# Attention pipeline: PSUM bank assignment of the probability transposes and value products, and the buffers that hold the transposed probabilities

A Trainium2 kernel in Tile, reviewed for correctness before it was run.

## The reference

~~~python
import math
import jax, jax.numpy as jnp
from jax import lax
import numpy as np
D_MODEL = 2048
BATCH = 1
SEQ = 256
DEPTH = 1
DEC_BATCH = 1
DEC_SEQ = 64
PAST_LEN = 512
CHUNK = 64
ATTN_WIDTH = 1024
SGU_WIDTH = 1024
HEAD_DIM = 64
N_HEADS = ATTN_WIDTH // HEAD_DIM
N_KV_HEADS = 2
GQA_GROUP = N_HEADS // N_KV_HEADS
WINDOW = 128
N_BAND = WINDOW // CHUNK
N_BUCKETS = 32
MAX_DISTANCE = 128
SGU_CHUNK = 128
SGU_GROUPS = 8
SGU_GROUP_CH = SGU_WIDTH // SGU_GROUPS
D_FF = 4 * D_MODEL
KV_WIDTH = N_KV_HEADS * HEAD_DIM
IN_WIDTH = ATTN_WIDTH + 2 * KV_WIDTH + 2 * SGU_WIDTH
EPS = 1e-6
NEG_INF = -1e30
kernel_name = 'hymba_swa_sink_gmlp_stream_step'
def rmsnorm(x, g):
    xf = x.astype(jnp.float32)
    y = xf * lax.rsqrt(jnp.mean(xf * xf, axis=-1, keepdims=True) + EPS)
    return (y * g.astype(jnp.float32)).astype(x.dtype)
def t5_bucket(n):
    half = N_BUCKETS // 2
    max_exact = half // 2
    offset = jnp.where(n < 0, half, 0)
    a = jnp.abs(n)
    af = jnp.maximum(a, 1).astype(jnp.float32)
    large = max_exact + (jnp.log(af / max_exact) / math.log(MAX_DISTANCE / max_exact)
                         * (half - max_exact)).astype(jnp.int32)
    large = jnp.minimum(large, half - 1)
    return offset + jnp.where(a < max_exact, a, large)
def rel_bias(table, q_pos, k_pos):
    n = q_pos[:, None] - k_pos[None, :]
    b = table[t5_bucket(n)].astype(jnp.float32)
    return jnp.transpose(b, (2, 0, 1)).reshape(N_KV_HEADS, GQA_GROUP, q_pos.shape[0], k_pos.shape[0])
def sink_attention(q, k, v, bias, sinks, valid=None):
    s = jnp.einsum('...qhgd,...khd->...hgqk', q, k).astype(jnp.float32) * (HEAD_DIM ** -0.5) + bias
    if valid is not None:
        s = jnp.where(valid, s, NEG_INF)
    sink = sinks.astype(jnp.float32)[..., None]
    m = jnp.maximum(jnp.max(s, axis=-1), sink)
    p = jnp.exp(s - m[..., None])
    w = p / (jnp.sum(p, axis=-1, keepdims=True) + jnp.exp(sink - m)[..., None])
    return jnp.einsum('...hgqk,...khd->...qhgd', w.astype(v.dtype), v)
def project(x, ln_g, w_in, q_g, k_g):
    lead = x.shape[:-1]
    z = rmsnorm(x, ln_g) @ w_in
    q = z[..., :ATTN_WIDTH].reshape(*lead, N_KV_HEADS, GQA_GROUP, HEAD_DIM)
    k = z[..., ATTN_WIDTH:ATTN_WIDTH + KV_WIDTH].reshape(*lead, N_KV_HEADS, HEAD_DIM)
    v = z[..., ATTN_WIDTH + KV_WIDTH:ATTN_WIDTH + 2 * KV_WIDTH].reshape(*lead, N_KV_HEADS, HEAD_DIM)
    zs = z[..., ATTN_WIDTH + 2 * KV_WIDTH:]
    return rmsnorm(q, q_g), rmsnorm(k, k_g), v, zs
def attn_prompt(q, k, v, table, sinks):
    b, s = q.shape[0], q.shape[1]
    n_c = s // CHUNK
    band = (N_BAND + 1) * CHUNK
    qc = q.reshape(b, n_c, CHUNK, N_KV_HEADS, GQA_GROUP, HEAD_DIM)
    pad = ((0, 0), (N_BAND * CHUNK, 0), (0, 0), (0, 0))
    kc = jnp.pad(k, pad).reshape(b, n_c + N_BAND, CHUNK, N_KV_HEADS, HEAD_DIM)
    vc = jnp.pad(v, pad).reshape(b, n_c + N_BAND, CHUNK, N_KV_HEADS, HEAD_DIM)
    kb = jnp.concatenate([kc[:, i:i + n_c] for i in range(N_BAND + 1)], axis=2)
    vb = jnp.concatenate([vc[:, i:i + n_c] for i in range(N_BAND + 1)], axis=2)
    bias = rel_bias(table, N_BAND * CHUNK + jnp.arange(CHUNK), jnp.arange(band))
    key_pos = jnp.arange(n_c)[:, None] * CHUNK + jnp.arange(band)[None, :] - N_BAND * CHUNK
    valid = (key_pos >= 0).reshape(n_c, 1, 1, 1, band)
    o = sink_attention(qc, kb, vb, bias, sinks, valid)
    return o.reshape(b, s, ATTN_WIDTH)
def attn_sample(q, k_all, v_all, table, sinks):
    b, t = q.shape[0], q.shape[1]
    n_k = k_all.shape[1]
    past = n_k - t
    bias = rel_bias(table, past + jnp.arange(t), jnp.arange(n_k))
    o = sink_attention(q, k_all, v_all, bias, sinks)
    return o.reshape(b, t, ATTN_WIDTH)
def sgu_inputs(zs, g):
    a = jax.nn.gelu(zs)
    return a[..., :SGU_WIDTH], rmsnorm(a[..., SGU_WIDTH:], g)
def sgu_mask(n):
    i = jnp.arange(n)
    return (i[None, :] // CHUNK) <= (i[:, None] // CHUNK)
def sgu_prompt(u, v, w_s, b_s):
    b, s = u.shape[0], u.shape[1]
    nb = s // SGU_CHUNK
    vb = v.reshape(b, nb, SGU_CHUNK, SGU_GROUPS, SGU_GROUP_CH)
    ws = jnp.where(sgu_mask(SGU_CHUNK)[None], w_s, 0)
    sp = jnp.einsum('gij,bnjgc->bnigc', ws, vb) + b_s.T[:, :, None]
    return u * sp.reshape(b, s, SGU_WIDTH)
def sgu_sample(u, v, w_s, b_s):
    b, t = u.shape[0], u.shape[1]
    ws = jnp.where(sgu_mask(t)[None], w_s[:, :t, :t], 0)
    sp = jnp.einsum('gij,bjgc->bigc', ws, v.reshape(b, t, SGU_GROUPS, SGU_GROUP_CH)) + b_s[:, :t].T[:, :, None]
    return u * sp.reshape(b, t, SGU_WIDTH)
def finish(x, attn_o, sgu_o, g_a, g_s, w_out, ln_ffn, w_up, w_down):
    mix = jnp.concatenate([rmsnorm(attn_o, g_a), rmsnorm(sgu_o, g_s)], axis=-1)
    x = x + mix @ w_out
    h = rmsnorm(x, ln_ffn)
    return x + jnp.square(jax.nn.relu(h @ w_up)) @ w_down
def setup_inputs(seed: int = 0) -> dict:
    key = jax.random.key(seed)
    ks = jax.random.split(key, 20)
    f32 = jnp.float32
    cache_len = min(WINDOW, PAST_LEN)
    def nrm(k, shape, scale):
        return jax.random.normal(k, shape, f32) * scale
    def gain(k, shape):
        return 1.0 + 0.05 * jax.random.normal(k, shape, f32)
    return {
        'x_prompt': nrm(ks[0], (BATCH, SEQ, D_MODEL), 1.0),
        'x_sample': nrm(ks[1], (DEC_BATCH, DEC_SEQ, D_MODEL), 1.0),
        'cache_attn_k': nrm(ks[2], (DEPTH, DEC_BATCH, cache_len, N_KV_HEADS, HEAD_DIM), 1.0),
        'cache_attn_v': nrm(ks[3], (DEPTH, DEC_BATCH, cache_len, N_KV_HEADS, HEAD_DIM), 1.0),
        'rel_bias_table': nrm(ks[4], (N_BUCKETS, N_HEADS), 0.5),
        'ln_mix_g': gain(ks[5], (DEPTH, D_MODEL)),
        'w_in': nrm(ks[6], (DEPTH, D_MODEL, IN_WIDTH), D_MODEL ** -0.5),
        'q_norm_g': gain(ks[7], (DEPTH, HEAD_DIM)),
        'k_norm_g': gain(ks[8], (DEPTH, HEAD_DIM)),
        'attn_sinks': nrm(ks[9], (DEPTH, N_KV_HEADS, GQA_GROUP), 0.5),
        'sgu_norm_g': gain(ks[10], (DEPTH, SGU_WIDTH)),
        'sgu_w': nrm(ks[11], (DEPTH, SGU_GROUPS, SGU_CHUNK, SGU_CHUNK), SGU_CHUNK ** -0.5),
        'sgu_b': 1.0 + 0.1 * jax.random.normal(ks[12], (DEPTH, SGU_GROUPS, SGU_CHUNK), f32),
        'out_norm_attn_g': gain(ks[13], (DEPTH, ATTN_WIDTH)),
        'out_norm_sgu_g': gain(ks[14], (DEPTH, SGU_WIDTH)),
        'w_out': nrm(ks[15], (DEPTH, ATTN_WIDTH + SGU_WIDTH, D_MODEL), (ATTN_WIDTH + SGU_WIDTH) ** -0.5),
        'ln_ffn_g': gain(ks[16], (DEPTH, D_MODEL)),
        'w_ffn_up': nrm(ks[17], (DEPTH, D_MODEL, D_FF), D_MODEL ** -0.5),
        'w_ffn_down': nrm(ks[18], (DEPTH, D_FF, D_MODEL), D_FF ** -0.5),
    }
def reference(x_prompt, x_sample, cache_attn_k, cache_attn_v, rel_bias_table, ln_mix_g, w_in,
              q_norm_g, k_norm_g, attn_sinks, sgu_norm_g, sgu_w, sgu_b, out_norm_attn_g,
              out_norm_sgu_g, w_out, ln_ffn_g, w_ffn_up, w_ffn_down):
    xp, xs = x_prompt, x_sample
    keep_p = min(WINDOW, xp.shape[1])
    kp_rows, vp_rows, ks_rows, vs_rows, sgu_rows = [], [], [], [], []
    for l in range(DEPTH):
        q, k, v, zs = project(xp, ln_mix_g[l], w_in[l], q_norm_g[l], k_norm_g[l])
        a_o = attn_prompt(q, k, v, rel_bias_table, attn_sinks[l])
        u, sv = sgu_inputs(zs, sgu_norm_g[l])
        s_o = sgu_prompt(u, sv, sgu_w[l], sgu_b[l])
        kp_rows.append(k[:, -keep_p:])
        vp_rows.append(v[:, -keep_p:])
        xp = finish(xp, a_o, s_o, out_norm_attn_g[l], out_norm_sgu_g[l], w_out[l],
                    ln_ffn_g[l], w_ffn_up[l], w_ffn_down[l])
        q, k, v, zs = project(xs, ln_mix_g[l], w_in[l], q_norm_g[l], k_norm_g[l])
        k_all = jnp.concatenate([cache_attn_k[l], k], axis=1)
        v_all = jnp.concatenate([cache_attn_v[l], v], axis=1)
        a_o = attn_sample(q, k_all, v_all, rel_bias_table, attn_sinks[l])
        u, sv = sgu_inputs(zs, sgu_norm_g[l])
        s_o = sgu_sample(u, sv, sgu_w[l], sgu_b[l])
        ks_rows.append(k)
        vs_rows.append(v)
        sgu_rows.append(sv)
        xs = finish(xs, a_o, s_o, out_norm_attn_g[l], out_norm_sgu_g[l], w_out[l],
                    ln_ffn_g[l], w_ffn_up[l], w_ffn_down[l])
    new_attn_k_prompt = jnp.stack(kp_rows)
    new_attn_v_prompt = jnp.stack(vp_rows)
    new_attn_k_sample = jnp.stack(ks_rows)
    new_attn_v_sample = jnp.stack(vs_rows)
    new_sgu_v_sample = jnp.stack(sgu_rows)
    return (xp, xs, new_attn_k_prompt, new_attn_v_prompt, new_attn_k_sample, new_attn_v_sample, new_sgu_v_sample)
_drawn_inputs = setup_inputs
def setup_inputs(seed=0):
    import zlib
    import numpy as np
    out = dict(_drawn_inputs(seed))
    spreads = {}
    factors = {'attn_sinks': 8.0}
    for name, (base, spread) in spreads.items():
        noise = np.random.default_rng([zlib.crc32(name.encode()), seed]).standard_normal(out[name].shape)
        drawn = base * np.exp(spread * noise) if base else spread * noise
        out[name] = __import__('jax').numpy.asarray(drawn.astype(out[name].dtype))
    for name, factor in factors.items():
        out[name] = (out[name] * factor).astype(out[name].dtype)
    return out
~~~

## The kernel before

This version failed with a data race:

~~~text
PsumBankConflict: PSUM bank conflict (core 0): PE WRITE(misc_1408) and the earlier PE WRITE(misc_1408) both use PSUM bank 7, partitions 0-31, and nothing orders them: the earlier instruction is PE instruction #759 and engine PE is only synchronized with PE instructions through #696. PSUM collision: two Tensor Engine matmuls from different row tiles (stationary operands at SBUF partitions 0 and 64, tiling mode 64x64) write the same PSUM bank quadrant (partitions 0-63 and 0-63) without ordering. The PE array runs different row tiles of one tiling mode concurrently; on trn2 this is NRT error 1004 (PSUM_COLLISION) at 4 or more fp32 columns per matmul and silently wrong sums at 1-2 columns. Order the two with a semaphore wait, or put them on different banks. (neuron-cc's scheduler fences such pairs, in a pass concourse does not run; Tile serializes the accesses to each PSUM bank.)
Prior Instruction I-1415 :  PE Matmult out=[dt.float32@misc_1408_set+256:[[512, 64], [1, 128]]] in=[dt.float32@kzv_439_set+2176:[[2432, 64], [1, 128]], dt.float32@kzv_439_set+1152:[[2432, 64], [1, 64]]] start_tensor_calc=False stop_tensor_calc=True tile_size=(64, 64) tile_position=(0, 0) 
Current Instruction I-1416 :  PE Matmult out=[dt.float32@misc_1408_set+384:[[512, 64], [1, 128]]] in=[dt.float32@kzv_439_set+157824:[[2432, 64], [1, 128]], dt.float32@kzv_439_set+156800:[[2432, 64], [1, 64]]] start_tensor_calc=False stop_tensor_calc=True tile_size=(64, 64) tile_position=(64, 0) 
~~~

~~~python
from contextlib import ExitStack, nullcontext
import concourse.bass as bass
import concourse.tile as tile
from concourse import mybir
from concourse._compat import with_exitstack
from concourse.masks import make_identity
F32 = mybir.dt.float32
F32R = mybir.dt.float32r
I32 = mybir.dt.int32
AF = mybir.ActivationFunctionType
ALU = mybir.AluOpType
AX = mybir.AxisListType
P = 128
T = 320
TP = 384
TT = [(0, 128), (128, 128), (256, 64)]
DM = 2048
KT = DM // P
DFF = 8192
FB = 16
EPS = 1e-6
GELU_A = 0.044715
GELU_S = 0.7978845608028654
HD = 64
@with_exitstack
def hymba_step_kernel(ctx: ExitStack, tc: tile.TileContext, i, o):
    nc = tc.nc
    const = ctx.enter_context(tc.tile_pool(name="const", bufs=1))
    actp = ctx.enter_context(tc.tile_pool(name="actp", bufs=2))
    wp = ctx.enter_context(tc.tile_pool(name="wp", bufs=3))
    sm = ctx.enter_context(tc.tile_pool(name="sm", bufs=2))
    phase1 = ExitStack()
    at = phase1.enter_context(tc.tile_pool(name="at", bufs=2))
    dram = ctx.enter_context(tc.tile_pool(name="dram", bufs=1, space=bass.MemoryType.DRAM))
    ps_acc = ctx.enter_context(tc.tile_pool(name="ps_acc", bufs=2, space=bass.MemoryType.PSUM))
    ps_sc = ctx.enter_context(tc.tile_pool(name="ps_sc", bufs=1, space=bass.MemoryType.PSUM))
    ps_m = ctx.enter_context(tc.tile_pool(name="ps_m", bufs=2, space=bass.MemoryType.PSUM))
    def misc():
        return ps_m.tile([P, 512], F32, name="misc", tag="misc")
    def score_bank(p, name="s_ps"):
        return ps_sc.tile([P, 512], F32, name=f"{name}{p}", tag=f"s{p}")
    def big(name):
        return actp.tile([P, KT, T], F32R, name=name, tag="A", bufs=2)
    def blk(name, shape, dt=F32):
        return actp.tile(shape, dt, name=name, tag="B", bufs=6)
    xv = i["xT"].rearrange("(kt p) t -> p kt t", p=P)
    xT = const.tile([P, KT, T], F32, name="xT")
    cols = const.tile([P, 58], F32, name="cols")
    g_mix, g_ffn = cols[:, 0:16], cols[:, 16:32]
    g_oa, g_os = cols[:, 32:40], cols[:, 40:48]
    g_q, g_k = cols[:, 48:49], cols[:, 49:50]
    g_sv = cols[:, 50:58]
    tab = const.tile([32, 16], F32, name="tab")
    oneh = sm.tile([32, 255], F32, name="oneh", tag="w1", bufs=3)
    nc.scalar.dma_start(out=cols, in_=i["cols"])
    idle = sm.tile([P, 256], F32, name="idle", tag="w1", bufs=3)
    nc.vector.memset(idle, 0.0)
    ident = const.tile([P, P], F32, name="ident")
    make_identity(nc, ident)
    nhalf = const.tile([P, 16], F32, name="nhalf")
    nc.vector.memset(nhalf, -0.5)
    warm = const.tile([P, 1], F32, name="warm")
    nc.scalar.activation(out=warm, in_=nhalf[:, 0:1], func=AF.Exp)
    warm_ps = misc()
    for _ in range(3):
        nc.tensor.matmul(out=warm_ps[:, 0:256], lhsT=idle[:, 0:128], rhs=idle[:, 0:256], start=True, stop=True)
    inv_1k = const.tile([P, 1], F32, name="inv_1k")
    nc.vector.memset(inv_1k, 1.0 / 1024)
    mean_dm = const.tile([P, P], F32R, name="mean_dm")
    nc.gpsimd.memset(mean_dm.bitcast(F32), 1.0 / DM)
    mean_1k = const.tile([P, P], F32R, name="mean_1k")
    nc.gpsimd.memset(mean_1k.bitcast(F32), 1.0 / 1024)
    mean_hd = const.tile([P, P], F32R, name="mean_hd")
    nc.gpsimd.memset(mean_hd.bitcast(F32), 0.0)
    for h in range(2):
        nc.gpsimd.memset(mean_hd[h * HD:(h + 1) * HD, h * HD:(h + 1) * HD].bitcast(F32), 1.0 / HD)
    hone = const.tile([P, 2], F32, name="hone")
    nc.vector.memset(hone, 0.0)
    nc.vector.memset(hone[0:HD, 0:1], 1.0)
    nc.vector.memset(hone[HD:P, 1:2], 1.0)
    loads, between, rests, steps, narrow, carry = [], [], [], [], [], []
    def load(out, in_):
        for o_, i_ in [(out, in_)] + [between.pop(0) for _ in range(min(4, len(between)))]:
            with tc.issue_after(loads[-1].ins) if loads else nullcontext():
                loads.append(nc.sync.dma_start(out=o_, in_=i_))
    def halves(raw, hi, lo, pinned=False):
        pin = tc.keep_in_program_order if pinned else lambda ins: ins
        return (pin(nc.scalar.activation(out=hi, in_=raw, func=AF.Copy)).ins,
                pin(nc.vector.tensor_tensor(out=lo, in0=raw, in1=hi.bitcast(F32), op=ALU.subtract)).ins)
    def w_tiles():
        return (wp.tile([P, 4, 256], F32R, name="w_hi", tag="w_hi", bufs=3),
                wp.tile([P, 4, 256], F32R, name="w_lo", tag="w_lo", bufs=3))
    def products(w, k0, nk, c0, ps, rh, rl, deep=None, between_pieces={}, halves_behind={}):
        wv = w.rearrange("(kt p) n -> p kt n", p=P)
        behind = carry.pop() if carry else None
        steps.clear()
        for a in range(0, nk, 4):
            raw = (deep or wp).tile([P, 4, 256], F32, name="w_raw", tag="w_raw")
            hi, lo = w_tiles()
            load(raw, wv[:, k0 + a:k0 + a + 4, c0:c0 + 256])
            with tc.issue_after(halves_behind[a // 4]()) if a // 4 in halves_behind else nullcontext():
                high, low = halves(raw, hi, lo)
            tail = isinstance(ps, list) and a + 4 == nk
            for k, g in [(k, g) for g in range(2) for k in range(4)] if tail else [(k, g) for k in range(4) for g in range(2)]:
                kk = a + k
                for x, (w_, r_) in enumerate(((hi, rh), (hi, rl), (lo, rh))):
                    out = ps[g][:, 0:T] if isinstance(ps, list) else ps[:, g, 0:T]
                    with tc.issue_after(behind) if behind else nullcontext():
                        mm = nc.tensor.matmul(out=out, lhsT=w_[:, k, g * P:(g + 1) * P], rhs=r_(kk),
                                              start=(kk == 0 and x == 0), stop=(kk == nk - 1 and x == 2))
            steps.append((high, low, mm.ins))
            if a // 4 in between_pieces:
                with tc.issue_after(mm.ins):
                    between_pieces[a // 4]()
                    behind = narrow[-1]
                if a + 4 == nk:
                    carry.append(behind)
    def sums(name):
        return sm.tile([P, T], F32, name=name, tag="ssq", bufs=2)
    def acc_tile():
        return ps_acc.tile([P, 2, 512], F32, name="acc", tag="acc")
    def product(w, k0, nk, c0, rh, rl, deep=None, apart=False, **kw):
        ps = [misc(), misc()] if apart else acc_tile()
        products(w, k0, nk, c0, ps, rh, rl, deep=deep, **kw)
        return ps
    def rstd_rows(sq, weight, eps):
        st = misc()
        for t in range(3):
            mm = nc.tensor.matmul(out=st[:, t:t + 1], lhsT=sq[:, t * P:(t + 1) * P], rhs=weight, start=True, stop=True)
        narrow.append(mm.ins)
        r = sm.tile([P, 3], F32, name="r_rows", tag="r_rows")
        nc.vector.tensor_scalar(out=r, in0=st[:, 0:3], scalar1=eps, scalar2=None, op0=ALU.add)
        rs = sm.tile([P, 3], F32, name="rs_rows", tag="rs_rows")
        nc.gpsimd.tensor_tensor(out=rs, in0=r, in1=nhalf[:, 0:3], op=ALU.pow)
        return rs
    def rstd(acc, mean, eps, out):
        hl = sm.tile([P, 2, T], F32R, name="n_hl", tag="w2", bufs=4)
        hi, lo = hl[:, 0], hl[:, 1]
        nc.scalar.activation(out=hi, in_=acc, func=AF.Copy)
        rests.append(nc.vector.tensor_tensor(out=lo, in0=acc, in1=hi.bitcast(F32), op=ALU.subtract).ins)
        ps = misc()
        nc.tensor.matmul(out=ps[:, 0:T], lhsT=mean, rhs=hi, start=True, stop=False)
        narrow.append(nc.tensor.matmul(out=ps[:, 0:T], lhsT=mean, rhs=lo, start=False, stop=True).ins)
        xt = sm.tile([P, 2, T], F32, name="n_xt", tag="w2", bufs=4)
        x, t = xt[:, 0], xt[:, 1]
        nc.vector.tensor_scalar(out=x, in0=ps[:, 0:T], scalar1=eps, scalar2=3e38, op0=ALU.add, op1=ALU.min)
        nc.vector.tensor_scalar(out=out.bitcast(I32), in0=x.bitcast(I32), scalar1=-0.5, scalar2=float(0x5F3759DF),
                                op0=ALU.mult, op1=ALU.add)
        for _ in range(3):
            nc.vector.tensor_tensor(out=t, in0=out, in1=out, op=ALU.mult)
            nc.vector.scalar_tensor_tensor(out=t, in0=t, scalar=-0.5, in1=x, op0=ALU.mult, op1=ALU.mult)
            nc.vector.scalar_tensor_tensor(out=out, in0=t, scalar=1.5, in1=out, op0=ALU.add, op1=ALU.mult)
        return out
    def spread(rs, out):
        bc = misc()
        for t, (t0, n) in enumerate(TT):
            mm = nc.tensor.matmul(out=bc[:, t0:t0 + n], lhsT=rs[:, t:t + 1].to_broadcast([P, P]),
                                  rhs=ident[:, 0:n], start=True, stop=True)
        narrow.append(mm.ins)
        nc.vector.tensor_copy(out=out, in_=bc[:, 0:T])
        return out
    def rstd_b(name):
        return sm.tile([P, T], F32, name=name, tag="rstd_b", bufs=2)
    def split(src, g, hi, lo, pinned=False):
        pin = tc.keep_in_program_order if pinned else lambda ins: ins
        pin(nc.scalar.activation(out=hi, in_=src, func=AF.Copy, scale=g))
        pin(nc.vector.scalar_tensor_tensor(out=lo, in0=src, scalar=g, in1=hi.bitcast(F32), op0=ALU.mult,
                                           op1=ALU.subtract))
    XH, XL = big("XH"), big("XL")
    xh, xl = (lambda k: XH[:, k]), (lambda k: XL[:, k])
    w_in = i["w_in"]
    qT = blk("qT", [P, 5, 8, 64])
    ao = blk("ao", [P, 8, T])
    kv_ps = acc_tile()
    q0_ps = [score_bank(g, "q0_ps") for g in range(2)]
    wv = w_in.rearrange("(kt p) n -> p kt n", p=P)
    for a, n in [(a, 1) for a in range(8)] + [(a, 2) for a in range(8, KT, 2)]:
        if a % 4 == 0:
            ahead = blk("w_first", [P, 2, 4, 256])
        raw = ahead[:, :, a % 4:a % 4 + n]
        load(xT[:, a:a + n], xv[:, a:a + n])
        for k in range(n if a else 0):
            load(raw[:, :, k], wv[:, a + k, 0:2048].rearrange("p (j c) -> p j c", j=2)[:, :, 0:256])
        for k in range(a, a + n):
            split(xT[:, k], g_mix[:, k:k + 1], XH[:, k], XL[:, k], pinned=True)
        hi, lo = [t.rearrange("p (j k) c -> p j k c", j=2)[:, :, 0:n] for t in w_tiles()]
        if a:
            high, low = halves(raw, hi, lo, pinned=True)
        else:
            for j in range(2):
                load(raw[:, j, 0], wv[:, 0, j * 1024:j * 1024 + 256])
                high, low = halves(raw[:, j, 0], hi[:, j, 0], lo[:, j, 0], pinned=True)
        for x, (w_, r_) in enumerate(((hi, xh), (hi, xl), (lo, xh))):
            for j, k, g in [(j, k, g) for j in range(2) for k in range(n) for g in range(2)]:
                ps = q0_ps[g] if j == 0 else kv_ps[:, g]
                mm = nc.tensor.matmul(out=ps[:, 0:T], lhsT=w_[:, j, k, g * P:(g + 1) * P], rhs=r_(a + k),
                                      start=(a + k == 0 and x == 0), stop=(a + k == KT - 1 and x == 2))
        steps.append((high, low, mm.ins))
        if a == 2:
            between.extend(((oneh, i["onehot"]), (tab, i["table"])))
        if a == 5:
            b_ps = misc()
            with tc.issue_after(mm.ins):
                nc.tensor.matmul(out=b_ps[0:16, 0:255], lhsT=tab, rhs=oneh, start=True, stop=True)
        if a == 7:
            b_row = sm.tile([16, 255], F32, name="b_row", tag="w1", bufs=3)
            with tc.issue_after(low):
                nc.vector.tensor_copy(out=b_row, in_=b_ps[0:16, 0:255])
            b_dram = dram.tile([16, 15, 255], F32, name="b_dram")
            nc.gpsimd.dma_start(out=b_dram, in_=b_row[:, None, :].to_broadcast([16, 15, 255]))
    kvx = blk("kvx", [P, 768])
    kn = kvx[:, 0:448]
    vT = kvx[:, 448:768]
    nc.sync.dma_start(out=kn[:, 256:384], in_=i["ckT"])
    kzv = blk("kzv", [P, 2432])
    kz = kzv[:, 0:896].rearrange("p (h k) -> p h k", h=2)
    vz = kzv[:, 896:1664].rearrange("p (x h d) -> p x h d", x=6, h=2)
    cv = i["cv"].rearrange("k (h d) -> k h d", h=2)
    between.append((vz[:, 5], cv))
    sinks = at.tile([P, 8], F32, name="sinks", bufs=1)
    nc.sync.dma_start(out=sinks, in_=i["sinks"])
    sgb = at.tile([P, 8, P], F32, name="sgb", bufs=1)
    wsT = at.tile([P, 8, P], F32, name="wsT", bufs=1)
    bias = at.tile([P, 2, 4, 192], F32, name="bias", bufs=1)
    HS = 15 * 255
    for hh in range(2):
        for p in range(2):
            for j in range(4):
                src = bass.AP(tensor=b_dram.tensor, offset=b_dram.offset + (4 * j + 2 * hh + p) * HS + 63,
                              ap=[[247, 8], [254, 8], [1, 192]])
                between.append((bias[hh * HD:(hh + 1) * HD, p, j], src))
    between.append((sgb.rearrange("p g i -> p (g i)"), i["sgu_b"].to_broadcast([P, 1024])))
    between.append((wsT, i["sgu_wT"]))
    ssq2 = sm.tile([P, 2, T], F32, name="ssq2", tag="w2", bufs=4)
    for k in range(0, KT, 2):
        sq = sm.tile([P, 2, T], F32, name="sq2", tag="w2", bufs=4) if k else ssq2
        with tc.issue_after(steps[min(8 + k // 2, 11)][0]):
            nc.scalar.activation(out=sq, in_=xT[:, k:k + 2], func=AF.Square)
        if k:
            nc.vector.tensor_tensor(out=ssq2, in0=ssq2, in1=sq, op=ALU.add)
    ssq = sums("ssq")
    nc.vector.tensor_tensor(out=ssq, in0=ssq2[:, 0], in1=ssq2[:, 1], op=ALU.add)
    kv = sm.tile([P, 2, T], F32, name="kv", tag="w2", bufs=4)
    with tc.issue_after(steps[-1][0]):
        nc.scalar.activation(out=kv, in_=kv_ps[:, :, 0:T], func=AF.Copy)
    rk, rx = rstd_b("rk"), rstd_b("rx")
    rq = at.tile([P, 4, 10], F32, name="rq", bufs=1)
    def evict_q(g, q_ps):
        qg = qT[:, :, 2 * g:2 * g + 2]
        rx_b = rx.rearrange("p (b t) -> p b t", b=5)
        if g == 0:
            for a in range(2):
                nc.vector.tensor_tensor(out=qg[:, :, a], in0=q_ps[a][:, 0:T].rearrange("p (b t) -> p b t", b=5),
                                        in1=rx_b, op=ALU.mult)
        else:
            nc.vector.tensor_tensor(out=qg.rearrange("p b a t -> p a b t"),
                                    in0=q_ps[:, :, 0:T].rearrange("p a (b t) -> p a b t", b=5),
                                    in1=rx_b[:, None].to_broadcast([P, 2, 5, 64]), op=ALU.mult)
        sq = sm.tile([P, 5, 2, 64], F32, name="qsq", tag="w2", bufs=4)
        nc.scalar.activation(out=sq, in_=qg, func=AF.Square)
        return sq
    def norm_q(g, sq):
        st = misc()
        for b in range(5):
            mm = nc.tensor.matmul(out=st[:, 2 * b:2 * b + 2], lhsT=sq[:, b].rearrange("p a t -> p (a t)"), rhs=hone,
                                  start=True, stop=True)
        narrow.append(mm.ins)
        r = at.tile([P, 10], F32, name="r_q", tag="r_q")
        nc.vector.tensor_scalar(out=r, in0=st[:, 0:10], scalar1=HD * EPS, scalar2=None, op0=ALU.add)
        nc.gpsimd.tensor_tensor(out=rq[:, g], in0=r, in1=nhalf[:, 0:10], op=ALU.pow)
    v0, v64, v128, v192, v256, vC = (vz[:, x] for x in range(6))
    def values(*xs):
        for x in xs:
            v, t0, twice = ((v0, 0, False), (v64, 64, False), (v128, 128, True), (v192, 192, True), (v256, 256, True))[x]
            vps = misc()
            for h in range(2 if twice else 1):
                if twice:
                    mm = nc.tensor.matmul(out=vps[h * HD:(h + 1) * HD, 0:P], lhsT=vT[:, t0:t0 + HD], rhs=ident,
                                          start=True, stop=True)
                else:
                    mm = nc.tensor.transpose(out=vps[:, 0:P], in_=vT[:, t0:t0 + P], identity=ident)
            narrow.append(mm.ins)
            nc.vector.tensor_copy(out=v, in_=vps[:, 0:P].rearrange("k (h d) -> k h d", h=2))
    q1_ps = product(w_in, 0, KT, 256, xh, xl, between_pieces={0: lambda: rstd(ssq, mean_dm, EPS, rx)},
                    halves_behind={2: lambda: rests[-1]})
    zk = kv[:, 0]
    nc.vector.tensor_tensor(out=zk, in0=zk, in1=rx, op=ALU.mult)
    nc.vector.tensor_tensor(out=vT, in0=kv[:, 1], in1=rx, op=ALU.mult)
    ksq = sums("ksq")
    nc.scalar.activation(out=ksq, in_=zk, func=AF.Square)
    q0_sq = evict_q(0, q0_ps)
    q1_sq = []
    def first_norms():
        rstd(ksq, mean_hd, EPS, rk)
        norm_q(0, q0_sq)
        q1_sq.append(evict_q(1, q1_ps))
    def keys():
        for dst, c in ((kn[:, 0:256], slice(0, 256)), (kn[:, 384:448], slice(256, 320))):
            nc.vector.scalar_tensor_tensor(out=dst, in0=zk[:, c], scalar=g_k, in1=rk[:, c], op0=ALU.mult, op1=ALU.mult)
        for h in range(2):
            hs = slice(h * HD, (h + 1) * HD)
            nc.vector.tensor_scalar(out=kz[hs, h], in0=kn[hs], scalar1=g_q[hs], scalar2=None, op0=ALU.mult)
        nc.gpsimd.dma_start(out=kz[HD:P, 0], in_=kz[0:HD, 0])
        nc.gpsimd.dma_start(out=kz[0:HD, 1], in_=kz[HD:P, 1])
        nc.gpsimd.dma_start(out=o["kpT"], in_=kn[:, 128:256])
        nc.gpsimd.dma_start(out=o["ksT"], in_=kn[:, 384:448])
        nc.gpsimd.dma_start(out=o["vpT"], in_=vT[:, 128:256])
        nc.gpsimd.dma_start(out=o["vsT"], in_=vT[:, 256:320])
        values(0, 1)
    q2_ps = product(w_in, 0, KT, 512, xh, xl,
                    between_pieces={0: first_norms, 1: lambda: norm_q(1, q1_sq[0]), 2: keys,
                                    3: lambda: values(2, 3)})
    q2_sq = evict_q(2, q2_ps)
    blocks = [
        (0, 0, 64, 128, v0, None),
        (64, 0, 128, 64, v0, None),
        (128, 0, 192, 0, v0, v128),
        (192, 64, 192, 0, v64, v192),
        (256, 256, 192, 0, vC, v256),
    ]
    sinks_pj = sinks.rearrange("x (p j) -> x p j", p=2)
    units = [(b, kv) for kv in range(2) for b in range(5)]
    probs = {}
    room = blk("vnat", [P, 2560])
    vnat = room[:, 0:2048].rearrange("p (t c) -> p t c", t=2)
    pts = [(kzv[:, 1664:2176], kzv[:, 2176:2432]),
           (room[:, 2048:2560], at.tile([P, 256], F32, name="pt1", bufs=1))]
    def scores(u):
        blk_, kv = units[u]
        q0, k0, nk, b0 = blocks[blk_][0:4]
        js = slice(2 * kv, 2 * kv + 2)
        s_ps = [score_bank(p) for p in range(2)]
        for j in range(2):
            a = 2 * (2 * kv + j)
            for p in range(2):
                hs = slice(p * HD, (p + 1) * HD)
                mm = nc.tensor.matmul(out=s_ps[p][:, j * nk:(j + 1) * nk],
                                      lhsT=qT[hs, blk_, a:a + 2].rearrange("p a t -> p (a t)"),
                                      rhs=kz[hs, kv, k0:k0 + nk], start=True, stop=True)
        narrow.append(mm.ins)
        s = at.tile([P, 2, 2, 192], F32, name="s", tag="s", bufs=3)
        if nk < P:
            nc.gpsimd.memset(s[:, :, :, nk:P], 0.0)
        for p in range(2):
            for j in range(2):
                c = 2 * blk_ + p
                nc.vector.scalar_tensor_tensor(out=s[:, p, j, 0:nk], in0=s_ps[p][:, j * nk:(j + 1) * nk],
                                               scalar=rq[:, 2 * kv + j, c:c + 1],
                                               in1=bias[:, p, 2 * kv + j, b0:b0 + nk], op0=ALU.mult, op1=ALU.add)
        m = at.tile([P, 2, 2], F32, name="m", tag="m")
        nc.vector.tensor_reduce(out=m, in_=s[:, :, :, 0:nk], axis=AX.X, op=ALU.max)
        sk = sinks_pj[:, :, js]
        nc.vector.tensor_tensor(out=m, in0=m, in1=sk, op=ALU.max)
        nm = at.tile([P, 2, 2], F32, name="nm", tag="nm")
        nc.vector.tensor_scalar(out=nm, in0=m, scalar1=-1.0, scalar2=None, op0=ALU.mult)
        es = at.tile([P, 2, 2], F32, name="es", tag="es")
        nc.vector.tensor_tensor(out=es, in0=sk, in1=m, op=ALU.subtract)
        nc.scalar.activation(out=es, in_=es, func=AF.Exp)
        den = at.tile([P, 2, 2], F32, name="den", tag="den")
        for p in range(2):
            for j in range(2):
                nc.scalar.activation(out=s[:, p, j, 0:nk], in_=s[:, p, j, 0:nk], func=AF.Exp, bias=nm[:, p, j:j + 1],
                                     accum_out=den[:, p, j:j + 1])
        nc.vector.tensor_tensor(out=den, in0=den, in1=es, op=ALU.add)
        nc.vector.reciprocal(out=den, in_=den)
        nc.gpsimd.tensor_tensor(out=s[:, :, :, 0:nk], in0=s[:, :, :, 0:nk],
                                in1=den[:, :, :, None].to_broadcast([P, 2, 2, nk]), op=ALU.mult)
        probs[u] = s
    def attend(i):
        t, v = i - 2, i - 3
        if 0 <= t < 10:
            (p0, p1), s = pts[t % 2], probs.pop(t)
            first = misc()
            with tc.issue_after(narrow[-1]):
                for p in range(2):
                    for j in range(2):
                        mm = nc.tensor.transpose(out=first[:, (2 * p + j) * P:(2 * p + j + 1) * P],
                                                 in_=s[:, p, j, 0:P], identity=ident)
            nc.vector.tensor_copy(out=p0, in_=first)
            narrow.append(mm.ins)
        two = 0 <= t < 10 and blocks[units[t][0]][5] is not None
        if two or 0 <= v < 10:
            second = misc()
        if two:
            with tc.issue_after(narrow[-1]):
                for p in range(2):
                    for j in range(2):
                        mm = nc.tensor.matmul(out=second[j * HD:(j + 1) * HD, p * P:(p + 1) * P],
                                              lhsT=s[:, p, j, P:192], rhs=ident, start=True, stop=True)
            narrow.append(mm.ins)
        if 0 <= v < 10:
            values_of(v, second[:, 256:512])
        if two:
            nc.vector.tensor_copy(out=p1, in_=second[:, 0:256])
        if i < 10:
            with tc.issue_after(narrow[-1]):
                scores(i)
    def values_of(u, o_ps):
        blk_, kv = units[u]
        q0, va, vb = (blocks[blk_][x] for x in (0, 4, 5))
        p0, p1 = pts[u % 2]
        with tc.issue_after(narrow[-1]):
            for p in range(2):
                mm = nc.tensor.matmul(out=o_ps[p * HD:(p + 1) * HD], lhsT=va[:, kv], rhs=p0[:, p * 256:(p + 1) * 256],
                                      start=True, stop=vb is None)
        if vb is not None:
            with tc.issue_after(mm.ins):
                for p in range(2):
                    for j in range(2):
                        js = slice(j * HD, (j + 1) * HD)
                        mm = nc.tensor.matmul(out=o_ps[p * HD:(p + 1) * HD, j * P:(j + 1) * P], lhsT=vb[js, kv],
                                              rhs=p1[js, p * P:(p + 1) * P], start=False, stop=True)
        narrow.append(mm.ins)
        nc.scalar.activation(out=ao[:, 4 * kv:4 * kv + 4, q0:q0 + 64],
                             in_=o_ps.rearrange("p (a q) -> p a q", a=4), func=AF.Copy)
    q3_ps = product(w_in, 0, KT, 768, xh, xl,
                    between_pieces={0: lambda: values(4), 1: lambda: (norm_q(2, q2_sq), attend(0)), 3: lambda: attend(1)})
    q3_sq = evict_q(3, q3_ps)
    def add_square(acc, src, first):
        if first:
            nc.scalar.activation(out=acc[:, 0:T], in_=src, func=AF.Square)
        else:
            sq = sm.tile([P, T], F32, name="sq", tag="w1", bufs=3)
            nc.scalar.activation(out=sq, in_=src, func=AF.Square)
            nc.gpsimd.tensor_tensor(out=acc[:, 0:T], in0=acc[:, 0:T], in1=sq, op=ALU.add)
    def gelu2(ps, out):
        z = sm.tile([P, 2, T], F32, name="z", tag="w2", bufs=4)
        nc.vector.tensor_tensor(out=z, in0=ps[:, :, 0:T], in1=rx[:, None, :].to_broadcast([P, 2, T]), op=ALU.mult)
        c = sm.tile([P, 2, T], F32, name="gc", tag="w2", bufs=4)
        nc.scalar.activation(out=c, in_=z, func=AF.Square)
        nc.vector.tensor_scalar(out=c, in0=c, scalar1=GELU_A, scalar2=1.0, op0=ALU.mult, op1=ALU.add)
        nc.gpsimd.tensor_tensor(out=c, in0=c, in1=z, op=ALU.mult)
        nc.scalar.activation(out=c, in_=c, func=AF.Tanh, scale=GELU_S)
        nc.vector.scalar_tensor_tensor(out=out, in0=c, scalar=1.0, in1=z, op0=ALU.add, op1=ALU.mult)
    gv = blk("gv", [P, 8, T])
    def sums_rows(name):
        t = at.tile([P, TP], F32, name=name, tag="ssq_rows", bufs=1)
        nc.gpsimd.memset(t[:, T:TP], 0.0)
        return t
    acc_v = sums_rows("acc_v")
    for g in range(4):
        v_ps = product(w_in, 0, KT, 2304 + g * 256, xh, xl, between_pieces={
            1: lambda: (norm_q(3, q3_sq) if g == 0 else None, attend(2 * g + 2)), 3: lambda: attend(2 * g + 3)})
        gelu2(v_ps, gv[:, 2 * g:2 * g + 2])
        for a in range(2 * g, 2 * g + 2):
            add_square(acc_v, gv[:, a], a == 0)
            nc.gpsimd.tensor_scalar(out=gv[:, a], in0=gv[:, a], scalar1=g_sv[:, a:a + 1], scalar2=None, op0=ALU.mult)
    nc.gpsimd.memset(wsT[HD:P, :, 0:HD], 0.0)
    vnat_s = at.tile([P, 1024], F32, name="vnat_s", bufs=1)
    nc.gpsimd.memset(vnat_s[HD:P], 0.0)
    rv = []
    def banks(n):
        return [misc() if x < 2 else score_bank(3 - x, "g_ps") for x in range(n)]
    def by_rows(*ths):
        for (t, h), vps in zip(ths, banks(len(ths))):
            t0, n = TT[t]
            for a in range(4):
                mm = nc.tensor.transpose(out=vps[0:n, a * P:(a + 1) * P], in_=gv[:, 4 * h + a, t0:t0 + n],
                                         identity=ident)
            dst = vnat[:, t] if t < 2 else vnat_s[0:HD]
            nc.scalar.activation(out=dst[:, h * 512:(h + 1) * 512], in_=vps[0:n], func=AF.Copy,
                                 scale=rv[0][0:n, t:t + 1])
        narrow.append(mm.ins)
        if ths[-1] == (2, 1):
            nc.gpsimd.dma_start(out=o["sgu_v"], in_=vnat_s[0:HD])
    def spatial(*gs):
        for g, sp_ps in zip(gs, banks(len(gs))):
            cs = slice(g * P, (g + 1) * P)
            for b in range(2):
                nc.tensor.matmul(out=sp_ps[:, b * P:(b + 1) * P], lhsT=vnat[:, b, cs], rhs=wsT[:, g], start=True,
                                 stop=True)
            mm = nc.tensor.matmul(out=sp_ps[:, 256:T], lhsT=vnat_s[:, cs], rhs=wsT[:, g, 0:HD], start=True, stop=True)
            nc.vector.tensor_tensor(out=gv[:, g, 0:256].rearrange("p (b i) -> p b i", b=2),
                                    in0=sp_ps[:, 0:256].rearrange("p (b i) -> p b i", b=2),
                                    in1=sgb[:, g, None, :].to_broadcast([P, 2, P]), op=ALU.add)
            nc.vector.tensor_tensor(out=gv[:, g, 256:T], in0=sp_ps[:, 256:T], in1=sgb[:, g, 0:HD], op=ALU.add)
        narrow.append(mm.ins)
    def rows_norm():
        rv.append(rstd_rows(acc_v, inv_1k, 4 * EPS))
    acc_s = sums("acc_s")
    rs_a, rm_a = [], rstd_b("rm_a")
    u_pieces = {
        0: {1: lambda: attend(10), 3: lambda: attend(11)},
        1: {0: rows_norm, 1: lambda: (attend(12), by_rows((0, 0), (1, 0), (2, 0))),
            2: lambda: by_rows((0, 1), (1, 1), (2, 1)), 3: lambda: spatial(0, 1, 2, 3)},
        2: {1: lambda: spatial(4, 5, 6, 7)},
        3: {0: lambda: rs_a.append(rstd_rows(acc_a, inv_1k, EPS)), 2: lambda: spread(rs_a[0], rm_a)}}
    gus = {}
    def gate(g):
        sp = gv[:, 2 * g:2 * g + 2]
        nc.vector.scalar_tensor_tensor(out=sp, in0=sp, scalar=0.5, in1=gus[g], op0=ALU.mult, op1=ALU.mult)
        for a in range(2 * g, 2 * g + 2):
            add_square(acc_s, gv[:, a], a == 0)
            nc.scalar.activation(out=SH[:, a], in_=gv[:, a], func=AF.Copy, scale=g_os[:, a:a + 1])
    for g in range(4):
        u_ps = product(w_in, 0, KT, 1280 + g * 256, xh, xl, between_pieces=u_pieces.get(g, {}))
        if g == 0:
            acc_a = sums_rows("acc_a")
            AH, AL = blk("AH", [P, 8, T], F32R), blk("AL", [P, 8, T], F32R)
        for x in range(2):
            a, (high, low, _) = 2 * g + x, steps[2 * x + 1]
            with tc.issue_after(high), tc.issue_after(low):
                split(ao[:, a], g_oa[:, a:a + 1], AH[:, a], AL[:, a])
        for x, a in enumerate(range(3 * g, min(3 * g + 3, 8))):
            with tc.issue_after(steps[x][0]):
                add_square(acc_a, ao[:, a], a == 0)
        if g:
            if g == 1:
                SH = blk("SH", [P, 8, T], F32R)
            gate(g - 1)
        gus[g] = sm.tile([P, 2, T], F32, name="gu", tag="w2", bufs=4)
        gelu2(u_ps, gus[g])
    gate(3)
    phase1.close()
    wf = ctx.enter_context(tc.tile_pool(name="wf", bufs=7))
    SL = blk("SL", [P, 8, T], F32R)
    H2H, H2L = big("H2H"), big("H2L")
    acc_x = sums("acc_x")
    rm_s = rstd_b("rm_s")
    for half, (hi, lo, rm) in enumerate(((AH, AL, rm_a), (SH, SL, rm_s))):
        for g in range(8):
            ps = product(i["w_out"], 8 * half, 8, g * 256, lambda k: hi[:, k], lambda k: lo[:, k], wf)
            t = sm.tile([P, 2, T], F32, name="to", tag="w2", bufs=4)
            nc.vector.tensor_tensor(out=t, in0=ps[:, :, 0:T], in1=rm[:, None, :].to_broadcast([P, 2, T]), op=ALU.mult)
            x1 = xT[:, 2 * g:2 * g + 2]
            nc.vector.tensor_tensor(out=x1, in0=x1, in1=t, op=ALU.add)
            if half == 0:
                with tc.issue_after(steps[0][1]):
                    nc.vector.scalar_tensor_tensor(out=SL[:, g], in0=gv[:, g], scalar=g_os[:, g:g + 1],
                                                   in1=SH[:, g].bitcast(F32), op0=ALU.mult, op1=ALU.subtract)
            if half == 0 and g == 2:
                rstd(acc_s, mean_1k, EPS, rm_s)
            if half == 1:
                for k in range(2 * g, 2 * g + 2):
                    split(xT[:, k], g_ffn[:, k:k + 1], H2H[:, k], H2L[:, k])
                    add_square(acc_x, xT[:, k], k == 0)
    r2 = rstd(acc_x, mean_dm, EPS, rstd_b("r2"))
    hh_, hl_ = (lambda k: H2H[:, k]), (lambda k: H2L[:, k])
    yv = o["yT"].rearrange("(kt p) t -> p kt t", p=P)
    nb = DFF // (FB * P)
    for b in range(nb):
        FH = [blk(f"FH{h}", [P, 8, T], F32R) for h in range(2)]
        FL = [blk(f"FL{h}", [P, 8, T], F32R) for h in range(2)]
        for g in range(FB // 2):
            ps = product(i["w_up"], 0, KT, (b * FB + 2 * g) * P, hh_, hl_, wf)
            t = sm.tile([P, 2, T], F32, name="tf", tag="w2", bufs=4)
            nc.vector.scalar_tensor_tensor(out=t, in0=ps[:, :, 0:T], scalar=0.0, in1=r2[:, None, :].to_broadcast([P, 2, T]),
                                           op0=ALU.max, op1=ALU.mult)
            nc.scalar.activation(out=t, in_=t, func=AF.Square)
            fs = slice(2 * (g % 4), 2 * (g % 4) + 2)
            fh, fl = FH[g // 4][:, fs], FL[g // 4][:, fs]
            nc.scalar.activation(out=fh, in_=t, func=AF.Copy)
            nc.vector.tensor_tensor(out=fl, in0=t, in1=fh.bitcast(F32), op=ALU.subtract)
        fh_, fl_ = (lambda k: FH[k // 8][:, k % 8]), (lambda k: FL[k // 8][:, k % 8])
        for g in range(8):
            last, end = b == nb - 1, b == nb - 1 and g == 7
            ps = product(i["w_down"], b * FB, FB, g * 256, fh_, fl_, wf, apart=end)
            parts = [(slice(2 * g, 2 * g + 2), slice(0, T), ps[:, :, 0:T])] if not end else \
                [(2 * g, slice(0, T), ps[0][:, 0:T])] + \
                [(2 * g + 1, c, ps[1][:, c]) for c in (slice(0, T // 2), slice(T // 2, T))]
            for a, c, p in parts:
                nc.vector.tensor_tensor(out=xT[:, a, c], in0=xT[:, a, c], in1=p, op=ALU.add)
                if last:
                    nc.sync.dma_start(out=yv[:, a, c], in_=xT[:, a, c])
def _onehot():
    import numpy as np
    lo = [0, 1, 2, 3, 4, 5, 6, 7, 8, 12, 16, 23, 32, 46, 64, 91]
    e = np.zeros((32, 255), np.float32)
    for m in range(255):
        n = 191 - m
        b = max(x for x in range(16) if lo[x] <= abs(n))
        e[b + (16 if n < 0 else 0), m] = 1.0
    return e
_OUTS = {"yT": [2048, 320], "kpT": [128, 128], "ksT": [128, 64], "vpT": [128, 128], "vsT": [128, 64],
         "sgu_v": [64, 1024]}
def kernel(**inputs):
    import numpy as np
    import concourse.bacc as _bacc
    from concourse.bass_utils import run_bass_kernel_spmd as _run
    f = {k: np.asarray(v) for k, v in inputs.items()}
    c = np.ascontiguousarray
    def col(g, n):
        return g.reshape(n, 128).T
    sink = f["attn_sinks"][0].reshape(4, 2, 2)
    feeds = {
        "xT": c(np.concatenate([f["x_prompt"][0], f["x_sample"][0]], 0).T),
        "cols": c(np.concatenate([
            col(f["ln_mix_g"][0], 16), col(f["ln_ffn_g"][0], 16),
            col(f["out_norm_attn_g"][0], 8), col(f["out_norm_sgu_g"][0], 8),
            np.tile(f["q_norm_g"][0], 2)[:, None], np.tile(f["k_norm_g"][0], 2)[:, None],
            col(f["sgu_norm_g"][0], 8)], 1)),
        "ckT": c(f["cache_attn_k"][0, 0].reshape(128, 128).T),
        "cv": c(f["cache_attn_v"][0, 0].reshape(128, 128)),
        "sinks": c(np.repeat(sink.transpose(1, 2, 0).reshape(2, 8), 64, 0)),
        "onehot": _onehot(),
        "table": c(f["rel_bias_table"]),
        "sgu_b": c(f["sgu_b"][0].reshape(1, 1024)),
        "sgu_wT": c(f["sgu_w"][0].transpose(2, 0, 1)),
        "w_in": c(f["w_in"][0]),
        "w_out": c(f["w_out"][0]),
        "w_up": c(f["w_ffn_up"][0]),
        "w_down": c(f["w_ffn_down"][0]),
    }
    nc = _bacc.Bacc("TRN2", target_bir_lowering=False, num_devices=1)
    i = {k: nc.dram_tensor("in_" + k, v.shape, mybir.dt.from_np(v.dtype), kind="ExternalInput").ap()
         for k, v in feeds.items()}
    o = {k: nc.dram_tensor("out_" + k, s, F32, kind="ExternalOutput").ap() for k, s in _OUTS.items()}
    with tile.TileContext(nc, schedule_with_timeline_sim=True) as tc:
        hymba_step_kernel(tc, i, o)
    r = _run(nc, [{"in_" + k: v for k, v in feeds.items()}], core_ids=[0]).results[0]
    g = {k: np.asarray(r["out_" + k]) for k in _OUTS}
    y = c(g["yT"].T)
    def heads(a):
        return c(a.T).reshape(1, 1, a.shape[1], 2, 64)
    return (y[0:256].reshape(1, 256, 2048), y[256:320].reshape(1, 64, 2048),
            heads(g["kpT"]), heads(g["vpT"]), heads(g["ksT"]), heads(g["vsT"]),
            g["sgu_v"].reshape(1, 1, 64, 1024))
~~~

## The change

The change removes the PSUM collision between the two 64-row value matmuls. Every `attend` step with transposes or value products now takes two misc banks, and the value output of row half `j` goes to `bank[j]`, so the two 64-row tiles never share a bank. Each bank holds two transposes, the 64-key tail and one value output. The probability buffers become `[P, 2, 384]`, so one copy per bank evacuates both transposed parts.

~~~diff
--- before.py
+++ after.py
@@ -320,12 +320,10 @@
     ]
     sinks_pj = sinks.rearrange("x (p j) -> x p j", p=2)
     units = [(b, kv) for kv in range(2) for b in range(5)]
     probs = {}
-    room = blk("vnat", [P, 2560])
-    vnat = room[:, 0:2048].rearrange("p (t c) -> p t c", t=2)
-    pts = [(kzv[:, 1664:2176], kzv[:, 2176:2432]),
-           (room[:, 2048:2560], at.tile([P, 256], F32, name="pt1", bufs=1))]
+    vnat = blk("vnat", [P, 2048]).rearrange("p (t c) -> p t c", t=2)
+    pts = [kzv[:, 1664:2432].rearrange("k (p c) -> k p c", p=2), at.tile([P, 2, 384], F32, name="pt1", bufs=1)]
     def scores(u):
         blk_, kv = units[u]
         q0, k0, nk, b0 = blocks[blk_][0:4]
         js = slice(2 * kv, 2 * kv + 2)
@@ -336,9 +334,9 @@
                 hs = slice(p * HD, (p + 1) * HD)
                 mm = nc.tensor.matmul(out=s_ps[p][:, j * nk:(j + 1) * nk],
                                       lhsT=qT[hs, blk_, a:a + 2].rearrange("p a t -> p (a t)"),
                                       rhs=kz[hs, kv, k0:k0 + nk], start=True, stop=True)
-        narrow.append(mm.ins)
+        last = mm
         s = at.tile([P, 2, 2, 192], F32, name="s", tag="s", bufs=3)
         if nk < P:
             nc.gpsimd.memset(s[:, :, :, nk:P], 0.0)
         for p in range(2):
@@ -365,55 +363,47 @@
         nc.vector.reciprocal(out=den, in_=den)
         nc.gpsimd.tensor_tensor(out=s[:, :, :, 0:nk], in0=s[:, :, :, 0:nk],
                                 in1=den[:, :, :, None].to_broadcast([P, 2, 2, nk]), op=ALU.mult)
         probs[u] = s
+        return last
     def attend(i):
         t, v = i - 2, i - 3
-        if 0 <= t < 10:
-            (p0, p1), s = pts[t % 2], probs.pop(t)
-            first = misc()
+        t, v = t if 0 <= t < 10 else None, v if 0 <= v < 10 else None
+        two = t is not None and blocks[units[t][0]][5] is not None
+        if t is not None or v is not None:
+            bank = [misc(), misc()]
+        def behind(mms):
             with tc.issue_after(narrow[-1]):
-                for p in range(2):
-                    for j in range(2):
-                        mm = nc.tensor.transpose(out=first[:, (2 * p + j) * P:(2 * p + j + 1) * P],
-                                                 in_=s[:, p, j, 0:P], identity=ident)
-            nc.vector.tensor_copy(out=p0, in_=first)
-            narrow.append(mm.ins)
-        two = 0 <= t < 10 and blocks[units[t][0]][5] is not None
-        if two or 0 <= v < 10:
-            second = misc()
+                narrow.append([mm() for mm in mms][-1].ins)
+        if t is not None:
+            s = probs.pop(t)
+            behind([lambda p=p, j=j: nc.tensor.transpose(out=bank[p][:, j * P:(j + 1) * P], in_=s[:, p, j, 0:P],
+                                                         identity=ident) for p in range(2) for j in range(2)])
         if two:
-            with tc.issue_after(narrow[-1]):
-                for p in range(2):
-                    for j in range(2):
-                        mm = nc.tensor.matmul(out=second[j * HD:(j + 1) * HD, p * P:(p + 1) * P],
-                                              lhsT=s[:, p, j, P:192], rhs=ident, start=True, stop=True)
-            narrow.append(mm.ins)
-        if 0 <= v < 10:
-            values_of(v, second[:, 256:512])
-        if two:
-            nc.vector.tensor_copy(out=p1, in_=second[:, 0:256])
+            behind([lambda p=p, j=j: nc.tensor.matmul(out=bank[p][j * HD:(j + 1) * HD, 256:384], lhsT=s[:, p, j, P:192],
+                                                      rhs=ident, start=True, stop=True)
+                    for p in range(2) for j in range(2)])
+        if v is not None:
+            blk_, kv = units[v]
+            q0, va, vb = (blocks[blk_][x] for x in (0, 4, 5))
+            pt = pts[v % 2]
+            out = lambda p, j: bank[j][p * HD:(p + 1) * HD, 384:512]
+            behind([lambda p=p, j=j: nc.tensor.matmul(out=out(p, j), lhsT=va[:, kv], rhs=pt[:, p, j * P:(j + 1) * P],
+                                                      start=True, stop=vb is None) for j in range(2) for p in range(2)])
+            if vb is not None:
+                hs = [slice(j * HD, (j + 1) * HD) for j in range(2)]
+                behind([lambda p=p, j=j: nc.tensor.matmul(out=out(p, j), lhsT=vb[hs[j], kv], rhs=pt[hs[j], p, 256:384],
+                                                          start=False, stop=True) for p in range(2) for j in range(2)])
         if i < 10:
-            with tc.issue_after(narrow[-1]):
-                scores(i)
-    def values_of(u, o_ps):
-        blk_, kv = units[u]
-        q0, va, vb = (blocks[blk_][x] for x in (0, 4, 5))
-        p0, p1 = pts[u % 2]
-        with tc.issue_after(narrow[-1]):
+            behind([lambda: scores(i)])
+        if v is not None:
+            for j in range(2):
+                nc.scalar.activation(out=ao[:, 4 * kv + 2 * j:4 * kv + 2 * j + 2, q0:q0 + 64],
+                                     in_=bank[j][:, 384:512].rearrange("p (a q) -> p a q", a=2), func=AF.Copy)
+        if t is not None:
             for p in range(2):
-                mm = nc.tensor.matmul(out=o_ps[p * HD:(p + 1) * HD], lhsT=va[:, kv], rhs=p0[:, p * 256:(p + 1) * 256],
-                                      start=True, stop=vb is None)
-        if vb is not None:
-            with tc.issue_after(mm.ins):
-                for p in range(2):
-                    for j in range(2):
-                        js = slice(j * HD, (j + 1) * HD)
-                        mm = nc.tensor.matmul(out=o_ps[p * HD:(p + 1) * HD, j * P:(j + 1) * P], lhsT=vb[js, kv],
-                                              rhs=p1[js, p * P:(p + 1) * P], start=False, stop=True)
-        narrow.append(mm.ins)
-        nc.scalar.activation(out=ao[:, 4 * kv:4 * kv + 4, q0:q0 + 64],
-                             in_=o_ps.rearrange("p (a q) -> p a q", a=4), func=AF.Copy)
+                n = 384 if two else 256
+                nc.vector.tensor_copy(out=pts[t % 2][:, p, 0:n], in_=bank[p][:, 0:n])
     q3_ps = product(w_in, 0, KT, 768, xh, xl,
                     between_pieces={0: lambda: values(4), 1: lambda: (norm_q(2, q2_sq), attend(0)), 3: lambda: attend(1)})
     q3_sq = evict_q(3, q3_ps)
     def add_square(acc, src, first):
~~~

## The check

The check is the build for the chip, then a run in the instruction-level simulator with its race detector on. The run must end, and the outputs must be finite and agree with the reference within bounds. The ways it can end:

A. it passes
B. a data race: two accesses to the same memory (SBUF, PSUM or DRAM) that nothing orders, a PSUM bank conflict among them
C. a semaphore race: a wait that different increments can meet, or an increment or clear that is not ordered with a wait and can change what the wait sees
D. deadlock or hang: instructions wait on each other for ever, whether the build finds the cycle, the simulator stops, or the run times out
E. NaN or inf turns up in an output or on the way
F. wrong values: finite, but they differ from the reference by more than the check allows
G. a read of memory that was never written or still holds another tile's data, or an access out of bounds
H. the build refuses the kernel: no space, an operand or instruction that the hardware rules do not allow, or a check of the builder such as low-precision accumulation
I. the chip stops the program with an error

## The review, before the run

**Row tiles against banks (the old fault).** `vb[hs[j], kv]` puts the stationary operand at partition 0 or 64 according to `j`, and `out(p, j)` is `bank[j][p * HD:(p + 1) * HD, 384:512]`. Of the `vb` products, bank 0 therefore sees only row tile 0, and bank 1 only row tile 64. In `scores`, row half `p` writes only `s_ps[p]`. The tail products and `va` products contract over all 128 rows. The reported conflict is closed.

**Accumulation bits.** Per bank, the order is transposes (0:256), tail (256:384, `start=True`), `va` (384:512, `start=True`), then `vb` (`start=False`). Nothing with `start=True` falls between `va` and `vb` on the same bank and quadrant. `behind` chains the groups through `narrow[-1]`, and accesses to one bank of one tile keep program order. Safe.

**PSUM space.** `ps_acc` takes 2×2 banks, `ps_sc` 2 and `ps_m` 2, which makes 8. `bank = [misc(), misc()]` takes both misc slots. Their readers, the ACT copy to `ao` and the DVE copy to `pts`, depend on nothing later, so no slot cycle appears. At i=12 only `v` is live, and both banks are written. At i=0 and i=1 no bank is taken.

**Reads of PSUM.** ACT reads 384:512 while DVE reads 0:n of the same bank. Tile orders same-bank accesses within a tile, and the previous version had the same pattern on `second`.

**Layout.** `n = 384 if two else 256` matches what was written. The tail rows at `j * HD` match `pt[hs[j], p, 256:384]`. `ao[:, 4 * kv + 2 * j : ...]` reproduces the old four-slot order. For nk=64, columns 64:128 are zeroed by the memset. `pts[t % 2]` and `pts[v % 2]` differ because v = t−1. Lambdas bind `p` and `j` by default arguments and are called at once. `scores` returns its last matmul. Safe.

**SBUF space: the least trusted place.** `pt1` grows from `[P, 256]` (1024 B per partition) to `[P, 2, 384]` (3072 B). Shrinking `vnat` from 2560 to 2048 elements returns nothing. Tag "B" has six slots sized to its largest tile, and `qT`, `ao`, `gv` and `AH` are all 2560 elements (10240 B).

Bytes per partition, small tiles padded to 32 B:
- `const`: xT 20480, ident and three mean tiles 2048, the rest 480, total 23008.
- `actp`: 2×20480 + 6×10240 = 102400.
- `wp`: w_raw, w_hi and w_lo, 3×4096 each, total 36864.
- `sm`: w1 3×1280, ssq 2×1280, w2 4×2560, rstd_b 2×1280, small 128, total 19328.
- `at`: sgb 4096, wsT 4096, bias 6144, s 3×3072, vnat_s 4096, ssq_rows 1536, small tiles 576, pt1 3072, total 32832.

The sum is 214432. The Trainium skill's SBUF page gives trn2 224 KiB per partition less 16 KiB of DMA-descriptor scratch, about 208 KiB, or 212992 B. The new version is 1440 B over. Dropping all padding saves only about 360 B, so it still does not fit.

The previous version summed to 212384, which fits with 608 B to spare. This agrees with its having built and run as far as the race report.

Other lines point to the same ceiling. The old `room` tile filled a B slot to exactly 2560 elements to hold two thirds of the second buffer. `wf` uses `bufs=7`, which gives 210272 B; eight would give 214368 B.

`at` is live together with `const`, `actp`, `wp` and `sm` until `phase1.close()`, so no later release helps. Pool allocation should fail while building, before any instruction is simulated.

**Numerics.** The arithmetic and accumulation order per output are unchanged, with no new source of NaN or drift.

The remaining doubt is the exact usable limit that the allocator enforces.

Chances: A 0.14, B 0.04, C 0.01, D 0.03, E 0.01, F 0.02, G 0.01, H 0.73, I 0.01.

Forecast: H.

## The result

The version was refused by the build.

~~~text
ValueError: Not enough space for pool "at" with 32.0625 kb per partition, max_allocated=0 in MemoryType.SB. There was 30.5 kb per partition left
  Pool allocated at kernel.py:33
  line 599, in kernel: hymba_step_kernel(tc, i, o)
~~~

## The repair

A later version passed the same check. Against the failing version:

~~~diff
--- before.py
+++ after.py
@@ -336,7 +336,7 @@
                                       lhsT=qT[hs, blk_, a:a + 2].rearrange("p a t -> p (a t)"),
                                       rhs=kz[hs, kv, k0:k0 + nk], start=True, stop=True)
         last = mm
-        s = at.tile([P, 2, 2, 192], F32, name="s", tag="s", bufs=3)
+        s = at.tile([P, 2, 2, 192], F32, name="s", tag="s", bufs=2)
         if nk < P:
             nc.gpsimd.memset(s[:, :, :, nk:P], 0.0)
         for p in range(2):
~~~

## Why

The fault is a budget in SBUF. The change replaces
`at.tile([P, 256], F32, name="pt1", bufs=1)`
with
`at.tile([P, 2, 384], F32, name="pt1", bufs=1)`.
Per partition the tile grows from 1024 bytes to 3072 bytes, so pool `at` grows by 2048 bytes.

The contents of `at` per partition, with each small tile padded to a multiple of 32 bytes, are:
- `sgb` 4096, `wsT` 4096 and `bias` 6144.
- `s` 3 × 3072 = 9216.
- `vnat_s` 4096, `acc_v`/`acc_a` (tag `ssq_rows`) 1536 and `pt1` 3072.
- `sinks` 32, `rq` 160, `r_q` 2 × 64, and `m`, `nm`, `es`, `den` 2 × 32 each: 576 together.

The sum is 32832 bytes, which is exactly the 32.0625 kb in the message. The message gives 30.5 kb, or 31232 bytes, as left for the pool. The shortfall is 1600 bytes.

By the same count the earlier version needed 30784 bytes (30.0625 kb), which fits in 30.5 kb with 448 bytes to spare. That version was built and ran as far as the race report. A growth of 2048 bytes does not fit into 448 spare bytes.

The growth comes from moving storage between pools. The old second probability buffer kept 512 columns in `room[:, 2048:2560]`, inside the tile allocated by `room = blk("vnat", [P, 2560])`. That cost nothing, because tag "B" has six slots sized to its largest tile, and `qT`, `ao` and `gv` already need 2560 elements each.

Shrinking `vnat` to `[P, 2048]` therefore gives nothing back, while the same 512 columns are now paid for in `at`. The first buffer, `kzv[:, 1664:2432]`, costs nothing extra: it is the tail that `kzv` already had.

The repair changes one line: `s` goes from `bufs=3` to `bufs=2`. This removes 3072 bytes, so `at` needs 29760 bytes (29.0625 kb) and fits with 1472 bytes to spare.

It is a cure and not a silencing, because two slots cover the life of `s`. `scores(i)` creates the tile for unit i, and `attend(i + 2)` reads it last, in the transposes and the tail matmuls. In that call those reads stand before `behind([lambda: scores(i)])`, which writes the next tile. So at most two tiles are needed in code order: the newest, and the one before it. The later version passed the full check with two slots. Whether the third slot had bought speed is not shown.

The assignment of the products to `bank[j]` takes no SBUF and is not what the build refused, although the larger `pt1` came in with the same rewriting of `attend`. It answers the earlier PSUM conflict, and the repair leaves it untouched. Since the repaired version passed with that code, the bank assignment holds under the checker.

The evidence does not settle how the space outside `at` adds up. Counting the other pools from the code gives 181600 bytes. If the usable limit is 208 KiB, the tool's figure implies 181760, which is 160 bytes more. The source of those 160 bytes is not shown.

## On a chip

No program was produced, so nothing reached a chip. The limit is a real one: the Trainium skill's SBUF page gives 224 KiB per partition on trn2, with 16 KiB of that reserved for DMA-descriptor scratch. If the other pools end at the same place, a layout of this size would have to take space from that reserve or from another tile; that was not run.

## The review in hindsight

The review chose the right letter and the right pool. The deciding step was "Shrinking `vnat` from 2560 to 2048 elements returns nothing", joined to the byte count of each pool. Its figure of 32832 bytes for `at` equals the tool's 32.0625 kb.

The totals around that figure are slightly off. The review put the overrun at 1440 bytes and the earlier slack at 608, where the message implies 1600 and 448. Its count of the other pools, or its limit, misses 160 bytes. The error leaned towards fitting, and it was small against the overrun, so the forecast did not depend on it. The review also flagged the allocator's exact limit as its remaining doubt.

## What to carry to other kernels

When a change moves a buffer out of spare columns of a shared-tag tile into a tile of its own, count both sides: the shared slots do not shrink while another tile of that tag stays as large. Add up the receiving pool with padding and `bufs`, and compare the growth with the slack of the last version that built. To win space back, look for a rotating tag with more slots than its lifetimes need, counting from the first write to the last read in code order, and run the whole check again with fewer slots.
